# A change to a kernel

A Trainium2 kernel in raw Bass. Each change is traced through the code before it is run; then its result is given, and at the end why.

## The inputs

From the reference program:

~~~python
D_MODEL = 2048
BATCH = 1
SEQ = 256
DEPTH = 2
N_MIXERS = 2
N_MOBA = (DEPTH + 1) // 2
N_RET = DEPTH // 2
MOBA_HEAD_DIM = 128
MOBA_HEADS = D_MODEL // MOBA_HEAD_DIM
MOBA_BLOCK = 256
MOBA_TOPK = 3
MOBA_Q_CHUNK = 32
ROPE_THETA = 10000.0
RET_HEADS = max(4, D_MODEL // 256)
RET_QK_DIM = D_MODEL // RET_HEADS
RET_V_DIM = 2 * D_MODEL // RET_HEADS
RET_CHUNK = 256
GN_EPS = 1e-5
FFN_DIM = 256 * ((8 * D_MODEL // 3 + 255) // 256)
CONV_WIDTH = 3
LN_EPS = 1e-5
DEEPNORM_ALPHA = (2 * DEPTH) ** 0.25
DEEPNORM_BETA = (8 * DEPTH) ** -0.25
PAD_MULT = math.lcm(MOBA_BLOCK, RET_CHUNK, MOBA_Q_CHUNK)
kernel_name = "moba_retnet_convffn_deepnorm_hybrid"
_drawn_inputs = setup_inputs
def setup_inputs(seed: int = 0) -> dict:
    key = jax.random.key(seed)
    ks = jax.random.split(key, 14)
    D, F = D_MODEL, FFN_DIM
    nrm = lambda k, shape, scale: jax.random.normal(k, shape, jnp.float32) * scale
    return {
        "x": nrm(ks[0], (BATCH, SEQ, D), 1.0),
        "moba_wqkv": nrm(ks[1], (N_MOBA, D, 3 * D), D ** -0.5),
        "moba_wo": nrm(ks[2], (N_MOBA, D, D), D ** -0.5 * DEEPNORM_BETA),
        "ret_wq": nrm(ks[3], (N_RET, D, RET_HEADS * RET_QK_DIM), D ** -0.5),
        "ret_wk": nrm(ks[4], (N_RET, D, RET_HEADS * RET_QK_DIM), D ** -0.5),
        "ret_wv": nrm(ks[5], (N_RET, D, RET_HEADS * RET_V_DIM), D ** -0.5),
        "ret_wg": nrm(ks[6], (N_RET, D, RET_HEADS * RET_V_DIM), D ** -0.5),
        "ret_wo": nrm(ks[7], (N_RET, RET_HEADS * RET_V_DIM, D),
                      (RET_HEADS * RET_V_DIM) ** -0.5 * DEEPNORM_BETA),
        "ffn_w_in": nrm(ks[8], (DEPTH, D, 2 * F), D ** -0.5),
        "ffn_conv_w": nrm(ks[9], (DEPTH, CONV_WIDTH, 2 * F), CONV_WIDTH ** -0.5),
        "ffn_conv_b": nrm(ks[10], (DEPTH, 2 * F), 0.01),
        "ffn_w_out": nrm(ks[11], (DEPTH, F, D), F ** -0.5 * DEEPNORM_BETA),
        "ln_g": 1.0 + nrm(ks[12], (DEPTH, 2, D), 0.02),
        "ln_b": nrm(ks[13], (DEPTH, 2, D), 0.02),
    }
def setup_inputs(seed=0):
    import zlib
    import numpy as np
    out = dict(_drawn_inputs(seed))
    spreads = {}
    factors = {'ffn_conv_b': 8.0}
    for name, (base, spread) in spreads.items():
        noise = np.random.default_rng([zlib.crc32(name.encode()), seed]).standard_normal(out[name].shape)
        drawn = base * np.exp(spread * noise) if base else spread * noise
        out[name] = __import__('jax').numpy.asarray(drawn.astype(out[name].dtype))
    for name, factor in factors.items():
        out[name] = (out[name] * factor).astype(out[name].dtype)
    return out
~~~

## The kernel

This version passes the check below. Parts that the changes do not touch are left out, as marked.

~~~python
from contextlib import ExitStack
import concourse.bass as bass
import numpy as np
from concourse import mybir
F32 = mybir.dt.float32
F32R = mybir.dt.float32r
ALU = mybir.AluOpType
ACT = mybir.ActivationFunctionType
AX_X = mybir.AxisListType.X
P = 128
D = 2048
SEQ = 256
DEPTH = 2
TT = SEQ // P
KT = D // P
COLS = 512
CK = 2
CHUNK = CK * COLS
RING = 4
HEADS = D // P
GROUP = COLS // P
GROUPS = HEADS // GROUP
RHEADS = 8
RDK = D // RHEADS
F = 256 * ((8 * D // 3 + 255) // 256)
FT = F // P
FSTEPS = F // COLS
NBLK = D // COLS
ALPHA = float((2 * DEPTH) ** 0.25)
EPS = 1e-5
NEG = -3.0e38
PIECE = CK * P
PIECES = D // PIECE
# ... lines 34 to 37 left out
X_LOADS = [slice(0, PIECE), slice(PIECE, COLS)] + [slice(c, c + COLS) for c in range(COLS, D, COLS)]
STORES = [(0, slice(c, c + COLS)) for c in range(0, D, COLS)] + [
    (1, slice(c, c + COLS)) for c in range(0, D - COLS, COLS)] + [
    (1, slice(c, c + PIECE)) for c in range(D - COLS, D, PIECE)]
TOKENS, FEATURES = (0, 0), (32, 48)
SLOT = CHUNK + 64
AHEAD = 4
FIRST_DONE = [None, 1, 2, 3, 4]
XCH = KT // CK
RCH = 2 * D // P // CK
HCH = FT // CK
XQ, RQ = XCH // RING, RCH // RING
OQ = 2 * HCH // RING
Q_ATTN = 0
Q_ATTN_LOOP = Q_ATTN + XQ
Q_WO = Q_ATTN_LOOP + GROUPS * 3 * XQ - XQ
Q_FFN0 = Q_WO + NBLK * XQ + 1
Q_OUT0 = Q_FFN0 + 2 * FSTEPS * XQ - 1
Q_RET = Q_OUT0 + NBLK // 2 * OQ + 1
Q_RET_LOOP = Q_RET + 1
Q_RWO = Q_RET_LOOP + RHEADS * 3 * XQ - XQ
Q_FFN1 = Q_RWO + NBLK * RQ + 1
Q_OUT1 = Q_FFN1 + 2 * FSTEPS * XQ - 1
TURNS = Q_OUT1 + NBLK // 2 * OQ
EARLY_FROM = [None, (Q_WO + 2 * XQ, XCH), (Q_OUT0 + OQ, HCH + 12), (Q_RWO + 3 * RQ, RCH - 2 * RING),
              (Q_OUT1 + OQ, HCH + 6)]
LAST_CHUNK = [None, 2 * XCH, 2 * HCH, RCH, 2 * HCH - RING]
N_WO = GROUPS
N_FFN0 = N_WO + NBLK // 2
N_OUT0 = N_FFN0 + FSTEPS
N_RET = N_OUT0 + NBLK // 2
N_RWO = N_RET + RHEADS
N_FFN1 = N_RWO + NBLK // 2
N_OUT1 = N_FFN1 + FSTEPS
NB_OUT0 = N_WO + NBLK // 2
NB_RET = NB_OUT0 + NBLK // 2
NB_RWO = NB_RET + RHEADS
NB_OUT1 = NB_RWO + NBLK // 2
NC_FFN0 = GROUPS
NC_RET = NC_FFN0 + FSTEPS
NC_FFN1 = NC_RET + RHEADS
NEXT_TURN = [None, Q_FFN0, Q_RET, Q_FFN1, TURNS]
B_USED = [None, NB_OUT0, NB_RET, NB_OUT1, NB_OUT1 + NBLK // 2]
PART_BEFORE = [None, 0, NORMS, 2 * NORMS, 3 * NORMS]
UNIT_COLS = [(t, slice(n * COLS, (n + 1) * COLS)) for t, n in UNITS]
def position(i, early):
    return i if early is None or i < early else i + min((i - early) // 2, RING)
def early_position(stage, s):
    turn, first = EARLY_FROM[stage]
    return RING * turn + first + 3 * s + 2
def build_trunk(nc, x, weights, attn_tab, causal, ident_in, ret_tab, decay_tab, conv_in, ln_g, ln_b, out):
    with ExitStack() as ctx:
        def sb(name, shape, dt=F32):
            return ctx.enter_context(nc.sbuf_tensor(name, shape, dt))
        def sem(name):
            return ctx.enter_context(nc.semaphore(name))
        h = sb("h", [P, TT, D])
        x_parts = sb("x_parts", [P, KT, 2, SEQ], F32R)
        x_hi, x_lo = x_parts[:, :, 0], x_parts[:, :, 1]
        x_parts_at = nc.sbuf_base - 4 * KT * 2 * SEQ
        raw = sb("raw", [P, RING, CK, COLS])
        w_hi = sb("w_hi", [P, RING, SLOT], F32R)
# ... lines 100 to 106 stand in the diff
        gn_stats = sb("gn_stats", [P, TT, 6])
        gn_mv = sb("gn_mv", [P, TT, 2])
        gn_ve = sb("gn_ve", [P, TT])
        gn_rstd = sb("gn_rstd", [P, TT])
        neg_half = sb("neg_half", [P, TT])
        eps_tile = sb("eps_tile", [P, TT])
        row_max = sb("row_max", [P, TT])
        neg_max = sb("neg_max", [P, 2, TT])
        row_sum = sb("row_sum", [P, 2, TT])
        row_inv = sb("row_inv", [P, 2, TT])
        word = 4
        idle_tile = sb("idle_tile", [P, 3 * P], F32R)
        sb("align", [P, 32])
        arena = sb("arena", [P, 2 * FT * SEQ])
        arena_at = nc.sbuf_base - word * 2 * FT * SEQ
        side = sb("side", [P, 2 * D])
        side_at = nc.sbuf_base - word * 2 * D
        def views(start, *parts):
            size = word * (2 * FT * SEQ if start == arena_at else 2 * D)
            got, at = [], 0
            for name, shape, dt in parts:
                got.append(nc.alloc_sbuf_tensor_at(name, shape, dt, offset=start + at))
# ... lines 129 to 131 left out
        ln_gain, ln_bias = views(side_at, ("ln_gain", [P, D], F32), ("ln_bias", [P, D], F32))
        conv_u, conv_g, conv_v = views(side_at, ("conv_u", [P, 4, SEQ], F32), ("conv_g", [P, 4, SEQ], F32),
                                       ("conv_v", [P, 4, SEQ], F32))
        gate_tok = nc.alloc_sbuf_tensor_at("gate_tok", [P, TT, COLS], F32, offset=side_at + 2 * word * 4 * SEQ)
        rot_a, rot_b, decay_sb = views(side_at, ("rot_a", [P, 4, SEQ], F32), ("rot_b", [P, 4, SEQ], F32),
                                       ("decay_sb", [P, RHEADS, SEQ], F32))
        o_hi, o_lo, q_t, k_t, v_sb, arot_a, arot_b, acos, asin, mask, probs, probs_t = views(
            arena_at, ("o_hi", [P, HEADS, SEQ], F32R), ("o_lo", [P, HEADS, SEQ], F32R),
            ("q_t", [P, GROUP, SEQ], F32), ("k_t", [P, GROUP, SEQ], F32), ("v_sb", [P, TT, COLS], F32),
# ... lines 141 to 143 left out
        hid_hi, hid_lo = views(arena_at, ("hid_hi", [P, FT, SEQ], F32R), ("hid_lo", [P, FT, SEQ], F32R))
        y_hi, y_lo, qk_r, rv_hi, rv_lo, gate, gy, s_t, rcos, rsin = views(
            arena_at, ("y_hi", [P, 2 * KT, SEQ], F32R), ("y_lo", [P, 2 * KT, SEQ], F32R),
            ("qk_r", [P, 2, 2, SEQ], F32), ("rv_hi", [P, TT, COLS], F32R), ("rv_lo", [P, TT, COLS], F32R), ("gate", [P, TT, COLS], F32),
            ("gy", [P, TT, COLS], F32), ("s_t", [P, 3 * P], F32), ("rcos", [P, SEQ], F32),
            ("rsin", [P, SEQ], F32))
        s_hi, s_lo = views(side_at, ("s_hi", [P, 3 * P], F32R), ("s_lo", [P, 3 * P], F32R))
        def early_views(stage, hi_at, lo_at, start=arena_at):
            return [nc.alloc_sbuf_tensor_at(f"early_{n}{stage}", [P, RING, CK, COLS], F32R, offset=start + at)
# ... lines 153 to 156 left out
        acc_ab, acc_cm = [ctx.enter_context(nc.psum_tensor(n, [P, 4, COLS], F32)) for n in ("acc_ab", "acc_cm")]
        acc_a, acc_b, acc_c, mid = acc_ab[:, 0:2], acc_ab[:, 2:4], acc_cm[:, 0:2], acc_cm[:, 2:4]
        def parts(s, place):
            return [w[:, s, at:at + CHUNK].rearrange("p (k n) -> p k n", k=CK)
                    for w, at in zip((w_hi, w_lo), place)]
        def by_feature(acc):
            return acc.rearrange("p b (f n) -> p (b f) n", n=SEQ)
        def x_bank(p):
            return by_feature((mid, acc_c)[p // 2 % 2])[:, 2 * (p % 2):2 * (p % 2) + 2]
        def unit_bank(u):
            return (mid, acc_c)[u // 2 % 2][:, u % 2].rearrange("p (f n) -> p f n", n=P)
# ... lines 168 to 173 left out
        x_in = [sem(f"x_in{q}") for q in range(len(X_LOADS))]
        raw_in = [sem(f"raw_in{s}") for s in range(RING)]
        tables_in = sem("tables_in")
        conv_par_in = sem("conv_par_in")
        ident_in_sem = sem("ident_in_sem")
        ret_tables_in = sem("ret_tables_in")
        ln_params_in = sem("ln_params_in")
        out_stored = sem("out_stored")
        hi_ready = sem("hi_ready")
        lo_ready = sem("lo_ready")
        products = sem("products")
        first_tile = sem("first_tile")
        a_free, b_free, c_free = sem("a_free"), sem("b_free"), sem("c_free")
        x_turned, x_hi_done, x_ready = sem("x_turned"), sem("x_hi_done"), sem("x_ready")
        arot_part, arot_done = sem("arot_part"), sem("arot_done")
        scores, masked, maxed, neg_maxed = sem("scores"), sem("masked"), sem("maxed"), sem("neg_maxed")
        exps, inverted, normed = sem("exps"), sem("inverted"), sem("normed")
        p_turned, p_copied, o_done, o_hi_done, o_ready = (
            sem("p_turned"), sem("p_copied"), sem("o_done"), sem("o_hi_done"), sem("o_ready"))
        gate_turned = sem("gate_turned")
        conv_copied, conv_start, conv_tap, gelu_done, gated, hid_hi_done, hid_ready = (
            sem("conv_copied"), sem("conv_start"), sem("conv_tap"), sem("gelu_done"), sem("gated"), sem("hid_hi_done"),
            sem("hid_ready"))
        summed, ln_stat, ln_mean, ln_eps, ln_scale, ln_part, ln_done = (
            sem("summed"), sem("ln_stat"), sem("ln_mean"), sem("ln_eps"), sem("ln_scale"),
            sem("ln_part"), sem("ln_done"))
        rrot_part, rrot_done, rscores, decayed, y_done, gn_stat, gn_mean, gn_eps, gn_scale, gn_done = (
            sem("rrot_part"), sem("rrot_done"), sem("rscores"), sem("decayed"), sem("y_done"),
            sem("gn_stat"), sem("gn_mean"), sem("gn_eps"), sem("gn_scale"), sem("gn_done"))
        y_gated, y_turned, y_hi_done, y_ready = (
            sem("y_gated"), sem("y_turned"), sem("y_hi_done"), sem("y_ready"))
        half0_in, half0_hi, half0_ready = sem("half0_in"), sem("half0_hi"), sem("half0_ready")
# ... lines 206 to 211 stand in the diff
            engine.wait_ge(ln_done, NORMS * 3 + i + 1)
            engine.dma_start(out[t * P:(t + 1) * P, cols], h[:, t, cols]).then_inc(out_stored, 16)
        @block.sync
        def _(sp):
            def load(s, chunk):
                sp.dma_start(raw[:, s], weights[chunk]).then_inc(raw_in[s], 16)
            def load_x(q):
                c = X_LOADS[q]
                sp.dma_start(h[:, :, c], x[:, c].rearrange("(t p) n -> p t n", p=P)).then_inc(x_in[q], 16)
            def load_half(k, signal):
                sp.dma_start(raw[:, 0, k], weights[0, :, k]).then_inc(signal, 16)
            load_half(0, half0_in)
            load_x(0)
            load_half(1, raw_in[0])
            load_x(1)
            load(1, 1)
            load_x(2)
            load(2, 2)
            load_x(3)
            load(3, 3)
            load_x(4)
            with sp.Fori(0, TURNS - 1) as i:
                for s in range(RING):
                    sp.wait_ge(lo_ready, RING * i + (s + 1))
                    sp.dma_start(raw[:, s], weights[bass.ds(RING * i + (RING + s), 1)].rearrange(
                        "a p k n -> p (a k) n")).then_inc(raw_in[s], 16)
            for i in range(0, len(STORES), 2):
# ... lines 239 to 248 stand in the diff
                    pe.matmul(o, xh[:, kt + k, c], wl[:, k], start=False, stop=False, skip_group_check=True)
                    done = pe.matmul(o, xl[:, kt + k, c], wh[:, k], start=False, stop=True,
                                     skip_group_check=True)
                return done
            def multiply_feature(acc, slot, k, xh, xl, kt, first):
                wh, wl = parts(slot, FEATURES)
                for f in range(4):
                    o = by_feature(acc)[:, f]
                    c = slice(f * P, (f + 1) * P)
                    pe.matmul(o, wh[:, k, c], xh[:, kt, :], start=first and f % 2 == 0, stop=False,
                              skip_group_check=True)
                    pe.matmul(o, wh[:, k, c], xl[:, kt, :], start=False, stop=False, skip_group_check=True)
                    last = pe.matmul(o, wl[:, k, c], xh[:, kt, :], start=False, stop=True, skip_group_check=True)
                return last
            def multiply(acc, count, s, xh, xl, kt, feature_major, first, counts=1):
                pe.wait_ge(lo_ready, count)
                if feature_major:
                    for k in range(CK):
                        last = multiply_feature(acc, s, k, xh, xl, kt + k, first and k == 0)
                else:
                    for t in range(TT):
                        last = multiply_tile(acc, t, parts(s, TOKENS), xh, xl, kt, first)
                last.then_inc(products, counts)
            def product(turn, chunks, acc, free, used, xh, xl, feature_major, slots={}, ready=None, at=0,
                        early_at=None, held=None, first=0):
                if free is not None:
                    pe.wait_ge(free, used)
                hold = 0 if held is None else RING
                def count(s):
                    return RING * turn + position(at + s, early_at) + 1
                def counts(s):
                    return position(at + s + 1, early_at) - position(at + s, early_at)
                for s in range(chunks - hold):
                    if ready is not None:
                        pe.wait_ge(ready[0], ready[1](s))
                    multiply(acc, count(s), (at + s) % RING, xh, xl, CK * (first + s), feature_major,
                             first + s == 0, counts(s))
                    for step in slots.get(s, ()):
                        step()
                if hold:
                    for s in range(chunks - hold, chunks):
                        pe.wait_ge(lo_ready, count(s))
                        done = multiply_tile(acc, 0, parts((at + s) % RING, TOKENS), xh, xl, CK * s, False)
                    done.then_inc(first_tile, 1)
                    for s in range(chunks - hold, chunks):
                        multiply_tile(acc, 1, parts((at + s) % RING, TOKENS), xh, xl, CK * s,
                                      False).then_inc(products, counts(s))
                        for step in held.get(chunks - s, ()):
                            step()
            def last_product(turn, used):
                eh, el = early[4]
# ... lines 300 to 315 stand in the diff
                pe.wait_ge(lo_ready, RING * turn + (s % RING + 1))
                wh, wl = parts(s % RING, FEATURES)
                for k in range(CK):
                    for f in range(4):
                        c = slice(f * P, (f + 1) * P)
                        pe.matmul(acc[:, f], wh[:, k, c],
                                  x_parts[:, CK * s + k].rearrange("p a n -> p (a n)"),
                                  start=s == 0 and k == 0, stop=False, skip_group_check=True)
                        last = pe.matmul(acc[:, f, SEQ:2 * SEQ], wl[:, k, c], x_hi[:, CK * s + k, :],
                                         start=False, stop=True, skip_group_check=True)
                last.then_inc(products, 1)
            def wide_product(turn, acc, free, used, slots={}):
                pe.wait_ge(free, used)
                for s in range(XCH):
                    wide_multiply(acc, turn + s // RING, s)
                    for step in slots.get(s, ()):
                        step()
            def turn_tile(p, f, o):
                for t in range(TT):
                    k = CK * p + f
                    last = pe.transpose(o[:, t * P:(t + 1) * P], h[:, t, k * P:(k + 1) * P], ident[:])
                return last
            def turn_piece(p):
                pe.wait_ge(x_in[1 if p == 1 else 1 + p * PIECE // COLS], 16)
                if p >= 4:
                    pe.wait_ge(x_ready, p - 3)
                for f in range(CK):
                    last = turn_tile(p, f, x_bank(p)[:, f])
                last.then_inc(x_turned, 1)
            def idle_matmuls(count):
                for _ in range(count):
                    pe.matmul(acc_b[:, 1, 0:3 * P], idle_tile[:, 0:P], idle_tile[:], start=True, stop=True,
                              skip_group_check=True)
            def first_product():
# ... lines 350 to 353 left out
                turn_tile(0, 0, acc_b[:, 0]).then_inc(tile0_turned, 1)
# ... lines 355 to 360 left out
                pe.wait_ge(lo_ready, 1)
                pe.wait_ge(x_ready, 1)
                multiply_feature(acc_a, 0, 1, x_hi, x_lo, 1, False).then_inc(products, 1)
                turn_piece(2)
                slots = {s: [lambda p=s + 3: turn_piece(p)] for s in range(PIECES - 3)}
                product(Q_ATTN, XCH - 1, acc_a, None, None, x_hi, x_lo, True, slots, x_tiles(0), at=1, first=1)
            def turn_unit(stage, u):
# ... lines 368 to 371 left out
                for f in range(4):
                    last = pe.transpose(unit_bank(u)[:, f], h[:, t, n * COLS + f * P:n * COLS + (f + 1) * P],
                                        ident[:])
                last.then_inc(x_turned, 1)
            def held_units(stage):
                return {2: [lambda: turn_unit(stage, 0)], 1: [lambda: turn_unit(stage, 1)]}
            def early_product(stage, turn, used):
                turns = {(0, 2): 2, (0, 3): 3, (1, 1): 4, (1, 2): 5}
                eh, el = early[stage]
                pe.wait_ge(a_free, used)
                pe.wait_ge(lo_ready, early_position(stage, RING - 1) + 1)
                for t in range(TT):
                    for s in range(RING):
                        pe.wait_ge(x_ready, PIECES * stage + TT * t + s // 2 + 1)
                        multiply_tile(acc_a, t, (eh[:, s], el[:, s]), x_hi, x_lo, CK * s, s == 0)
                        if (t, s) in turns:
                            turn_unit(stage, turns[t, s])
                for s in range(RING):
                    kt = CK * (RING + s)
                    pe.wait_ge(lo_ready, RING * turn + s + 1)
                    for t in range(TT):
                        pe.wait_ge(x_ready, PIECES * stage + 4 + s // 2 * TT + t + 1)
                        last = multiply_tile(acc_a, t, parts(s, TOKENS), x_hi, x_lo, kt, False)
                        if s == 1 and t == 0:
                            turn_unit(stage, 7)
                    last.then_inc(products, 1)
# ... lines 398 to 404 left out
            def head_turn(g, i, free=None, count=None):
                hd = GROUP * g + i
                pe.wait_ge(normed, TT * hd + TT)
                if free is not None:
                    pe.wait_ge(free, count)
                for c in range(3):
                    last = pe.transpose(mid[:, 1, c * P:(c + 1) * P], probs[:, i % 2, c * P:(c + 1) * P], ident[:])
                last.then_inc(p_turned, 1)
            def head_values(g, i, free, count):
                hd = GROUP * g + i
                pe.wait_ge(p_copied, hd + 1)
                pe.wait_ge(c_free, g + 1)
                pe.wait_ge(free, count)
                c = slice(i * P, (i + 1) * P)
# ... lines 419 to 422 left out
            def group(g):
                turn = Q_ATTN_LOOP + 3 * XQ * g
                product(turn, XCH, acc_b, None, None, x_hi, x_lo, True)
                product(turn + XQ, XCH, acc_c, None, None, x_hi, x_lo, False, {
# ... lines 427 to 441 left out
            product(Q_WO + XQ, XCH, acc_b, b_free, N_WO, o_hi, o_lo, False)
            product(Q_WO + 2 * XQ, XCH, acc_a, a_free, N_WO + 1, o_hi, o_lo, False)
            product(Q_WO + 2 * XQ, XCH, acc_b, b_free, N_WO + 1, o_hi, o_lo, False, at=XCH, early_at=EARLY_FROM[1][1],
                    held=held_units(1))
            def ffn(layer, q_in, n_in, nc_in, q_out, n_out, nb_out, last):
                stage = 2 * layer + 1
                early_product(stage, q_in, n_in)
                def turn_gate():
                    pe.wait_ge(conv_copied, 2 * FSTEPS * layer + 1)
                    for f in range(4):
                        for t in range(TT):
                            done = pe.transpose(by_feature(acc_b)[:, f, t * P:(t + 1) * P],
                                                gate_tok[:, t, f * P:(f + 1) * P], ident[:])
                    done.then_inc(gate_turned, 1)
                wide_product(q_in + 1, acc_cm, c_free, nc_in, {0: [turn_gate]})
# ... lines 457 to 472 left out
            def retention_scores(hd):
                pe.wait_ge(rrot_done, 2 * hd + 2)
                for m in range(TT):
                    for d in range(2):
                        last = pe.matmul(mid[:, 0, m * SEQ:SEQ + m * P], qk_r[:, 1, d, m * P:(m + 1) * P],
                                         qk_r[:, 0, d, m * P:SEQ], start=d == 0, stop=d == 1,
                                         skip_group_check=True)
                last.then_inc(rscores, 1)
            def retention_values(hd):
                pe.wait_ge(s_ready, hd + 1)
                pe.wait_ge(a_free, N_RET + hd + 1)
                for o, c, t, first in ((1, 0, 0, True), (0, 1, 0, True), (0, 2, 1, False)):
# ... lines 485 to 487 left out
                    last = pe.matmul(mid[:, o], s_lo[:, c], rv_hi[:, t], start=False, stop=True,
                                     skip_group_check=True)
                last.then_inc(y_done, 1)
            def retention_turn(hd):
                pe.wait_ge(y_gated, hd + 1)
                o = by_feature(mid)
                for f in range(4):
                    for t in range(TT):
                        last = pe.transpose(o[:, f, t * P:(t + 1) * P], gy[:, t, f * P:(f + 1) * P], ident[:])
                last.then_inc(y_turned, 1)
# ... lines 498 to 516 left out
        def _(act):
            def copy(o, i):
                return act.activation(o, i, ACT.Copy)
            def round_chunk(turn, at, slot, place):
                act.wait_ge(raw_in[at % RING], 16 * (turn + at // RING) + 16)
                copy(parts(slot, place)[0], raw[:, at % RING]).then_inc(hi_ready, 1)
            def stream(turn, chunks, slots={}, behind={}, place=TOKENS, then=TOKENS, at=0, early_at=None):
                for s in range(chunks):
                    act.wait_ge(products, RING * turn + position(at + s, early_at) + 1)
# ... lines 526 to 538 left out
            def load_ln_params(stage, n):
                c = slice(n * COLS, (n + 1) * COLS)
                act.dma_start(ln_gain[:, c], ln_g[stage - 1, c].partition_broadcast(P)).then_inc(ln_params_in, 16)
                act.dma_start(ln_bias[:, c], ln_b[stage - 1, c].partition_broadcast(P)).then_inc(ln_params_in, 16)
            def ln_slots(stage, first):
                return {first + 2 * n: [lambda n=n: load_ln_params(stage, n)] for n in range(NBLK)}
            def round_x(p):
                act.wait_ge(x_turned, p + 1)
                copy(x_hi[:, CK * p:CK * p + CK], x_bank(p)).then_inc(x_hi_done, 1)
# ... lines 548 to 553 left out
            def early_stream(stage, turn, last):
                units = {1: [0], 2: [1], 3: [2, 3, 4, 5]}
                for s in range(RING):
                    held = LAST_CHUNK[stage] - RING + s
                    act.wait_ge(products, RING * EARLY_FROM[stage][0] + position(held, EARLY_FROM[stage][1]) + 1)
# ... lines 559 to 565 left out
            copy(parts(0, FEATURES)[0][:, 0], raw[:, 0, 0]).then_inc(half0_hi, 1)
            act.wait_ge(tile0_turned, 1)
            copy(x_hi[:, 0], acc_b[:, 0, 0:SEQ]).then_inc(tile0_hi, 1)
# ... lines 569 to 571 left out
            copy(parts(0, FEATURES)[0][:, 1], raw[:, 0, 1]).then_inc(hi_ready, 1)
# ... lines 573 to 585 left out
            def values_copy(dst, acc, free):
                copy(dst[:], acc).then_inc(free, 1)
# ... lines 588 to 618 left out
            def conv_first_part(acc):
                copy(conv_u[:], acc[:, :, 0:SEQ]).then_inc(conv_copied, 1)
# ... lines 621 to 627 left out
            def ffn(layer, q_in, n_in, nc_in, q_out, last):
# ... lines 629 to 632 left out
                def gate_feature():
                    act.wait_ge(gate_turned, layer + 1)
                    copy(conv_u[:], by_feature(acc_b)).then_inc(a_free, 1)
                def gate_start(i):
                    conv_last_tap(layer, 4 * i, a_free, n_in + i, conv_g)
                def gelu(i):
                    act.wait_ge(conv_tap, 16 * (FSTEPS * layer + i) + 8)
# ... lines 640 to 642 left out
                def round_hidden(i):
                    act.wait_ge(gated, FSTEPS * layer + i + 1)
                    copy(hid_hi[:, bass.ds(4 * i, 4), :], conv_v[:]).then_inc(hid_hi_done, 1)
# ... lines 646 to 661 left out
                def hidden_done():
                    act.wait_ge(hid_ready, FSTEPS * (layer + 1))
# ... lines 664 to 676 left out
            def make_gate():
                act.activation(gate[:], acc_c, ACT.Silu).then_inc(c_free, 1)
# ... lines 679 to 707 left out
        def _(pool):
            def ln_rsqrt(n):
                for t in range(TT):
                    pool.wait_ge(ln_mean, TT * n + t + 1)
                    pool.tensor_tensor(ln_ve[:, t:t + 1], ln_mv[:, t, 1:2], eps_tile[:, t:t + 1],
                                       ALU.add).then_inc(ln_eps, 1)
# ... lines 714 to 722 left out
            with pool.Fori(0, RHEADS) as hd:
                pool.wait_ge(gn_mean, TT * hd + TT)
                pool.tensor_tensor(gn_ve[:], gn_mv[:, :, 1], eps_tile[:], ALU.add).then_inc(gn_eps, 1)
# ... lines 726 to 730 left out
        def _(dve):
            def split_chunk(turn, at, slot, place):
                dve.wait_ge(hi_ready, RING * turn + at + 1)
                wh, wl = parts(slot, place)
                dve.tensor_tensor(wl, raw[:, at % RING], wh.bitcast(F32), ALU.subtract).then_inc(lo_ready, 1)
            def stream(turn, chunks, slots={}, behind={}, place=TOKENS, then=TOKENS, at=0, early_at=None):
                for s in range(chunks):
                    dve.wait_ge(products, RING * turn + position(at + s, early_at) + 1)
                    for step in slots.get(s, ()):
                        step()
                    split_chunk(turn, position(at + s + RING, early_at), (at + s) % RING,
                                place if s + RING < chunks else then)
                    for step in behind.get(s, ()):
                        step()
            def split_early(stage, s):
                at = early_position(stage, s)
                dve.wait_ge(hi_ready, at + 1)
                eh, el = early[stage]
                dve.tensor_tensor(el[:, s], raw[:, at % RING], eh[:, s].bitcast(F32),
                                  ALU.subtract).then_inc(lo_ready, 1)
            def early_slots(stage, at):
                return {EARLY_FROM[stage][1] - at + 2 * s + 1 - RING: [lambda s=s: split_early(stage, s)]
                        for s in range(RING)}
            def low_x(p):
                dve.wait_ge(x_hi_done, p + 1)
                c = slice(CK * p, CK * p + CK)
                dve.tensor_tensor(x_lo[:, c], x_bank(p), x_hi[:, c].bitcast(F32),
                                  ALU.subtract).then_inc(x_ready, 1)
            def low_unit(stage, u):
                t, n = UNITS[u]
                dve.wait_ge(x_hi_done, PIECES * stage + u + 1)
                k, c = slice(4 * n, 4 * n + 4), slice(t * P, (t + 1) * P)
                dve.tensor_tensor(x_lo[:, k, c], unit_bank(u), x_hi[:, k, c].bitcast(F32),
                                  ALU.subtract).then_inc(x_ready, 1)
            def low_part(o, a, hi, signal):
                dve.tensor_tensor(o, a, hi.bitcast(F32), ALU.subtract).then_inc(signal, 1)
            wh, wl = parts(0, FEATURES)
            dve.wait_ge(half0_hi, 1)
            low_part(wl[:, 0], raw[:, 0, 0], wh[:, 0], half0_ready)
            dve.wait_ge(tile0_hi, 1)
            low_part(x_lo[:, 0], acc_b[:, 0, 0:SEQ], x_hi[:, 0], tile0_ready)
# ... lines 772 to 774 left out
            low_part(wl[:, 1], raw[:, 0, 1], wh[:, 1], lo_ready)
# ... lines 776 to 778 left out
            def rotate(occ, acc, free, used, dst):
                if isinstance(occ, int) and occ == 0:
                    dve.wait_ge(tables_in, 48)
                p4 = by_feature(acc)
                cb = acos[:].unsqueeze(1).broadcast_to([P, GROUP, SEQ])
                sb_ = asin[:].unsqueeze(1).broadcast_to([P, GROUP, SEQ])
                dve.tensor_tensor(arot_a[:], p4, cb, ALU.mult).then_inc(arot_part, 1)
                dve.tensor_tensor(arot_b[0:64], p4[64:128], sb_[64:128], ALU.mult).then_inc(arot_part, 1)
                dve.tensor_tensor(arot_b[64:128], p4[0:64], sb_[0:64], ALU.mult).then_inc(free, 1)
                dve.wait_ge(arot_part, 2 * occ + 2)
                dve.wait_ge(free, used + 1)
                dve.tensor_tensor(dst[:], arot_a[:], arot_b[:], ALU.add).then_inc(arot_done, 1)
            def head_max(g, i):
# ... lines 792 to 794 left out
                dve.tensor_tensor(both, both, mask[:].unsqueeze(1).broadcast_to([P, 2, P]),
                                  ALU.add).then_inc(masked, 1)
# ... lines 797 to 800 left out
                dve.tensor_scalar(neg_max[:, i % 2], row_max[:], -float(P) ** -0.5, None,
                                  ALU.mult).then_inc(neg_maxed, 1)
            def head_norm(g, i):
# ... lines 804 to 807 left out
                for t, c in ((0, slice(0, P)), (1, slice(P, 3 * P))):
                    dve.tensor_scalar(probs[:, i % 2, c], probs[:, i % 2, c], row_inv[:, i % 2, t:t + 1], None,
                                      ALU.mult).then_inc(normed, 1)
# ... lines 811 to 815 left out
            def group(g, then):
                turn = Q_ATTN_LOOP + 3 * XQ * g
                stream(turn, XCH, {
                    XCH - 1: [lambda: rotate(2 * g + 1, acc_b, b_free, g, k_t)]}, place=FEATURES, then=TOKENS)
# ... lines 820 to 827 left out
                        2: [lambda: head_max(g, 3)],
                        3: [lambda: head_norm(g, 3), lambda: head_low(g, 2)],
                        5: [lambda: head_low(g, 3)]}
            def residual(stage, n, acc, free, used):
                occ = NBLK * (stage - 1) + n
                for t, (signal) in ((0, summed), (1, free)):
                    c = h[:, t, bass.ds(COLS * n, COLS)]
                    dve.scalar_tensor_tensor(out=c, in0=c, scalar=ALPHA, in1=acc[:, t], op0=ALU.mult,
                                             op1=ALU.add).then_inc(signal, 1)
                dve.wait_ge(summed, occ + 1)
                dve.wait_ge(free, used + 1)
                for t in range(TT):
                    dve.bn_stats(ln_stats[:, t, bass.ds(n, 1), :].rearrange("p a s -> p (a s)"),
                                 h[:, t, bass.ds(COLS * n, COLS)]).then_inc(ln_stat, 1)
            def last_residual(stage, t, done, count, wait=True):
                c = slice(D - COLS, D)
                dve.wait_ge(done, count)
                dve.scalar_tensor_tensor(out=h[:, t, c], in0=h[:, t, c], scalar=ALPHA, in1=acc_b[:, t],
                                         op0=ALU.mult, op1=ALU.add).then_inc(b_free if t else summed, 1)
                if t == 0:
                    dve.wait_ge(summed, NBLK * stage)
                else:
# ... lines 850 to 856 stand in the diff
                dve.scalar_tensor_tensor(out=h[:, t, c], in0=h[:, t, c], scalar=ln_mv[:, t, 0:1],
                                         in1=ln_gain[:, c], op0=ALU.subtract, op1=ALU.mult).then_inc(ln_part, 1)
            def scale_shift(stage, part, t, c):
                dve.wait_ge(ln_part, PART_BEFORE[stage] + part + 1)
                if c.start == 0:
                    dve.wait_ge(ln_scale, TT * (stage - 1) + t + 1)
                dve.scalar_tensor_tensor(out=h[:, t, c], in0=h[:, t, c], scalar=ln_rstd[:, t:t + 1],
                                         in1=ln_bias[:, c], op0=ALU.mult, op1=ALU.add).then_inc(ln_done, 1)
            def layer_norm(stage, turn):
                def middle(u):
                    center(stage, u, *UNIT_COLS[u])
                def scaled(u):
                    scale_shift(stage, CENTERED.index(u), *UNIT_COLS[u])
                def low(u):
                    low_unit(stage, u)
                dve.wait_ge(ln_params_in, 32 * NBLK * stage)
                last_residual(stage, 0, first_tile, FIRST_DONE[stage])
                middle(0)
                middle(1)
                scaled(0)
                scaled(1)
                middle(4)
                low(0)
                last_residual(stage, 1, products, RING * turn, wait=False)
                low(1)
                dve.wait_ge(ln_mean, TT * stage)
                middle(2)
                middle(3)
                scaled(2)
                scaled(3)
                low(2)
                split_chunk(turn, 0, 0, TOKENS)
                low(3)
                middle(5)
                scaled(4)
                middle(6)
                scaled(5)
                low(4)
                split_chunk(turn, 1, 1, TOKENS)
                low(5)
                middle(7)
                scaled(6)
                scaled(7)
                split_chunk(turn, 2, 2, TOKENS)
                low(6)
# ... lines 902 to 916 stand in the diff
                   place=FEATURES, then=FEATURES)
            with dve.Fori(0, GROUPS - 1) as g:
                tail = group(g, FEATURES)
                tail[XCH - 1] = [lambda: rotate(2 * g + 2, acc_a, a_free, g + 1, q_t)]
                stream(Q_ATTN_LOOP + 2 * XQ + 3 * XQ * g, XCH, tail, place=FEATURES, then=FEATURES)
            tail = group(GROUPS - 1, TOKENS)
            tail[XCH - 1] = [lambda: residual(1, 0, acc_a, a_free, N_WO)]
            stream(Q_WO, XCH, tail)
            stream(Q_WO + XQ, XCH, {XCH - 1: [lambda: residual(1, 1, acc_b, b_free, N_WO)]})
            stream(Q_WO + 2 * XQ, 2 * XCH - RING, {XCH - 1: [lambda: residual(1, 2, acc_a, a_free, N_WO + 1)]},
                   early_slots(1, 0), early_at=EARLY_FROM[1][1])
            layer_norm(1, Q_FFN0)
            def conv_sum(acc, occ, free):
                dve.wait_ge(conv_copied, occ + 1)
                dve.tensor_tensor(conv_u[:], acc[:, :, SEQ:2 * SEQ], conv_u[:], ALU.add).then_inc(free, 1)
            def conv_taps(layer, occ, feature, dst):
                for column, shift in ((2, 1), (1, 2)):
                    for f in range(4):
                        par = conv_par[:, layer, bass.ds(feature + f, 1), column:column + 1]
                        if shift == 1:
                            dve.wait_ge(conv_start, 4 * occ + f + 1)
                        else:
                            dve.wait_ge(conv_tap, 8 * occ + f + 1)
                        dve.scalar_tensor_tensor(out=dst[:, f, shift:SEQ], in0=conv_u[:, f, 0:SEQ - shift],
                                                 scalar=par.rearrange("p a b -> p (a b)"), in1=dst[:, f, shift:SEQ],
                                                 op0=ALU.mult, op1=ALU.add).then_inc(conv_tap, 1)
            def ffn(layer, q_in, n_in, nc_in, q_out, n_out, nb_out, last):
                def gate_taps(i):
                    conv_taps(layer, 2 * (FSTEPS * layer + i), 4 * i, conv_g)
                def value_taps(i):
                    n = FSTEPS * layer + i
# ... lines 948 to 950 left out
                    dve.tensor_tensor(conv_v[:], conv_v[:], conv_g[:], ALU.mult).then_inc(gated, 1)
                def low_hidden(i):
                    n = FSTEPS * layer + i
                    dve.wait_ge(hid_hi_done, n + 1)
                    c = bass.ds(4 * i, 4)
                    dve.tensor_tensor(hid_lo[:, c, :], conv_v[:], hid_hi[:, c, :].bitcast(F32),
                                      ALU.subtract).then_inc(hid_ready, 1)
                def gate_sum(i):
                    return {XCH - 1: [lambda: conv_sum(acc_ab, 2 * (FSTEPS * layer + i), a_free)]}
                def value_block(i):
                    return {1: [lambda: gate_taps(i)],
                            XCH - 1: [lambda: conv_sum(acc_cm, 2 * (FSTEPS * layer + i) + 1, c_free)]}
# ... lines 963 to 965 left out
                stream(q_in + 1, XCH, {2: [lambda: gate_taps(0)], XCH - 1: [
                    lambda: conv_sum(acc_cm, 2 * FSTEPS * layer + 1, c_free)]}, place=FEATURES, then=FEATURES)
                stream(q_in + 1 + XQ, XCH, merged(behind_value(0), gate_sum(1)), place=FEATURES, then=FEATURES)
                with dve.Fori(0, FSTEPS - 2) as i:
# ... lines 970 to 973 left out
                stream(q_out - XQ, XCH, value_block(FSTEPS - 1), place=FEATURES, then=TOKENS)
                stage = 2 * layer + 2
                stream(q_out, HCH, merged(behind_value(FSTEPS - 1), {
                    HCH - 1: [lambda: residual(stage, 0, acc_a, a_free, n_out)]}))
                stream(q_out, HCH, {HCH - 1: [lambda: residual(stage, 1, acc_b, b_free, nb_out)]}, at=HCH)
                stream(q_out + OQ, HCH, {HCH - 1: [lambda: residual(stage, 2, acc_a, a_free, n_out + 1)]})
                if last:
                    stream(q_out + OQ, HCH - 2 * RING, behind=early_slots(4, HCH), at=HCH, early_at=EARLY_FROM[4][1])
                    last_layer_norm(stage)
                else:
                    stream(q_out + OQ, HCH - RING, behind=early_slots(2, HCH), at=HCH, early_at=EARLY_FROM[2][1])
                    layer_norm(stage, Q_RET)
            ffn(0, Q_FFN0, N_FFN0, NC_FFN0, Q_OUT0, N_OUT0, NB_OUT0, False)
            def rotate_qk(hd):
                if isinstance(hd, int) and hd == 0:
                    dve.wait_ge(ret_tables_in, 48)
                p4 = by_feature(acc_b)
                dve.tensor_tensor(rot_a[:], p4, rcos[:].unsqueeze(1).broadcast_to([P, 4, SEQ]),
                                  ALU.mult).then_inc(rrot_part, 1)
                dve.tensor_tensor(rot_b[:], p4, rsin[:].unsqueeze(1).broadcast_to([P, 4, SEQ]),
                                  ALU.mult).then_inc(b_free, 1)
                dve.wait_ge(rrot_part, hd + 1)
                dve.wait_ge(b_free, NB_RET + hd + 1)
# ... lines 997 to 999 left out
                dve.tensor_tensor(qk_r[:, :, 1], b[:, :, 0], a[:, :, 1], ALU.add).then_inc(rrot_done, 1)
            def decay_scores(hd):
                dve.wait_ge(rscores, hd + 1)
                for c in (slice(0, SEQ), slice(SEQ, 3 * P)):
                    width = c.stop - c.start
                    dve.scalar_tensor_tensor(
                        out=s_t[:, c], in0=mid[:, 0, c], scalar=float(RDK) ** -0.5,
                        in1=decay_sb[:, bass.ds(hd, 1), 0:width].rearrange("p a n -> p (a n)"),
                        op0=ALU.mult, op1=ALU.mult).then_inc(decayed, 1)
# ... lines 1009 to 1014 left out
            def group_stats(hd):
                dve.wait_ge(y_done, hd + 1)
                for t in range(TT):
                    dve.bn_stats(gn_stats[:, t], mid[:, 1 - t, :]).then_inc(gn_stat, 1)
                dve.wait_ge(gn_stat, TT * hd + TT)
            def group_mean(hd):
                for t in range(TT):
                    dve.bn_aggr(gn_mv[:, t], gn_stats[:, t]).then_inc(gn_mean, 1)
            def group_norm(hd):
                dve.wait_ge(gn_scale, hd + 1)
                for t in range(TT):
                    dve.tensor_scalar(gy[:, t], mid[:, 1 - t, :], gn_mv[:, t, 0:1], gn_rstd[:, t:t + 1],
                                      ALU.subtract, ALU.mult).then_inc(gn_done, 1)
            def gate_y(hd):
                dve.wait_ge(gn_done, TT * hd + TT)
                dve.wait_ge(c_free, NC_RET + hd + 1)
                dve.tensor_tensor(gy[:], gy[:], gate[:], ALU.mult).then_inc(y_gated, 1)
# ... lines 1032 to 1036 left out
            def retention_head(hd):
                turn = Q_RET_LOOP + 3 * XQ * hd
                stream(turn, XCH, {XCH - 1: [lambda: rotate_qk(hd)]}, place=FEATURES, then=TOKENS)
# ... lines 1040 to 1053 left out
            for n in range(1, NBLK - 1):
                stream(Q_RWO + n * RQ, RCH, {RCH - 1: [
                    lambda: residual(3, n, (acc_a, acc_b)[n % 2], (a_free, b_free)[n % 2],
                                     (N_RWO, NB_RWO)[n % 2] + n // 2)]})
            stream(Q_RWO + 3 * RQ, RCH - RING, behind=early_slots(3, 0), early_at=EARLY_FROM[3][1])
            layer_norm(3, Q_FFN1)
            ffn(1, Q_FFN1, N_FFN1, NC_FFN1, Q_OUT1, N_OUT1, NB_OUT1, True)
def column_blocks(w):
    rows, cols = w.shape
    return w.reshape(rows // (CK * P), CK, P, cols // COLS, COLS).transpose(3, 0, 2, 1, 4)
def weight_stream(inp):
# ... lines 1065 to 1082 left out
    parts = []
# ... lines 1084 to 1090 left out
    split = HCH - 2 * RING
    last = w_out[1][NBLK - 1]
    parts += with_early(list(w_out[1][:NBLK - 1]) + [last[:split], last[split + RING:]], 4, last[split:split + RING])
    return np.ascontiguousarray(np.concatenate(parts, axis=0))
# ... lines 1095 to 1128 left out
~~~

## The check

Each version is built for the chip and then run in the instruction-level simulator with its race detector on. The run must end, and the outputs must be finite and agree with the reference within bounds. A version can fail by a data race, a semaphore race, a deadlock, NaN or inf, wrong values, a read of memory that it has not written, or a refusal by the build. The simulator fills memory that was never written with NaN and refuses most reads of bytes that still belong to an earlier tile.

## Change 1, to the kernel above

~~~diff
--- before.py
+++ after.py
@@ -100,7 +100,7 @@
         w_lo = sb("w_lo", [P, RING, SLOT], F32R)
         conv_par = sb("conv_par", [P, DEPTH, 2 * FT, 4])
         ident = sb("ident", [P, P])
-        ln_stats = sb("ln_stats", [P, TT, NBLK, 6])
+        ln_stats = sb("ln_stats", [P, TT, NBLK + 1, 6])
         ln_mv = sb("ln_mv", [P, TT, 2])
         ln_ve = sb("ln_ve", [P, TT])
         ln_rstd = sb("ln_rstd", [P, TT])
@@ -206,6 +206,7 @@
         tile0_turned, tile0_hi, tile0_ready = sem("tile0_turned"), sem("tile0_hi"), sem("tile0_ready")
         rv_rounded, s_rounded, s_ready = sem("rv_rounded"), sem("s_rounded"), sem("s_ready")
         half_set, idle_set = sem("half_set"), sem("idle_set")
+        first_half, half_summed = sem("first_half"), sem("half_summed")
         block = ctx.enter_context(nc.Block())
         def store(engine, i):
             t, cols = STORES[i]
@@ -239,10 +240,10 @@
                 store(sp, i)
         @block.tensor
         def _(pe):
-            def multiply_tile(acc, t, weight_parts, xh, xl, kt, first):
-                o = acc[:, t]
+            def multiply_tile(acc, t, weight_parts, xh, xl, kt, first, cols=slice(0, COLS), bank=None):
+                o = acc[:, t if bank is None else bank, 0:cols.stop - cols.start]
                 c = slice(t * P, (t + 1) * P)
-                wh, wl = weight_parts
+                wh, wl = [w[:, :, cols] for w in weight_parts]
                 for k in range(CK):
                     pe.matmul(o, xh[:, kt + k, c], wh[:, k], start=first and k == 0, stop=False,
                               skip_group_check=True)
@@ -300,16 +301,21 @@
                 split = HCH - 2 * RING
                 def count(s):
                     return RING * turn + position(HCH + s, EARLY_FROM[4][1]) + 1
+                def held_pass(acc, t, cols, bank, first):
+                    for s in range(RING):
+                        multiply_tile(acc, t, (eh[:, s], el[:, s]), hid_hi, hid_lo, CK * (split + s), first and s == 0,
+                                      cols, bank)
+                    for s in range(RING):
+                        pe.wait_ge(lo_ready, count(split + s))
+                        done = multiply_tile(acc, t, parts((HCH + split + s) % RING, TOKENS), hid_hi, hid_lo,
+                                             CK * (split + RING + s), False, cols, bank)
+                    return done
                 product(turn, split, acc_b, b_free, used, hid_hi, hid_lo, False, at=HCH, early_at=EARLY_FROM[4][1])
                 pe.wait_ge(lo_ready, early_position(4, RING - 1) + 1)
-                for t in range(TT):
-                    for s in range(RING):
-                        done = multiply_tile(acc_b, t, (eh[:, s], el[:, s]), hid_hi, hid_lo, CK * (split + s), False)
-                    for s in range(RING):
-                        pe.wait_ge(lo_ready, count(split + s))
-                        done = multiply_tile(acc_b, t, parts((HCH + split + s) % RING, TOKENS), hid_hi, hid_lo,
-                                             CK * (split + RING + s), False)
-                    done.then_inc((first_tile, products)[t], (1, RING)[t])
+                held_pass(acc_b, 0, slice(0, COLS), 0, False).then_inc(first_tile, 1)
+                pe.wait_ge(c_free, NC_FFN1 + FSTEPS)
+                held_pass(acc_c, 1, slice(0, COLS // 2), 0, True).then_inc(first_half, 1)
+                held_pass(acc_c, 1, slice(COLS // 2, COLS), 1, True).then_inc(products, RING)
             def x_tiles(stage):
                 return (x_ready, lambda s: PIECES * stage + s + 2)
             def wide_multiply(acc, turn, s):
@@ -850,7 +856,7 @@
                     dve.wait_ge(b_free, B_USED[stage])
                 dve.bn_stats(ln_stats[:, t, NBLK - 1], h[:, t, c]).then_inc(ln_stat, 1)
                 dve.wait_ge(ln_stat, TT * NBLK * stage - 1 + t)
-                dve.bn_aggr(ln_mv[:, t], ln_stats[:, t].rearrange("p a s -> p (a s)")).then_inc(ln_mean, 1)
+                dve.bn_aggr(ln_mv[:, t], ln_stats[:, t, 0:NBLK].rearrange("p a s -> p (a s)")).then_inc(ln_mean, 1)
                 if wait:
                     dve.wait_ge(ln_mean, TT * (stage - 1) + t + 1)
             def center(stage, i, t, c):
@@ -902,15 +908,33 @@
                 low(7)
                 split_chunk(turn, 3, 3, TOKENS)
             def last_layer_norm(stage):
-                dve.wait_ge(ln_params_in, 32 * NBLK * stage)
-                for t, (done, count) in ((0, (first_tile, FIRST_DONE[stage])), (1, (products, RING * TURNS))):
+                def normalise(t):
                     mine = [i for i in range(len(STORES)) if STORES[i][0] == t]
-                    last_residual(stage, t, done, count)
                     center(stage, mine[0], *STORES[mine[0]])
                     for i in mine:
                         if i + 1 in mine:
                             center(stage, i + 1, *STORES[i + 1])
                         scale_shift(stage, i, *STORES[i])
+                last = slice(D - COLS, D)
+                def half_residual(n, done, count):
+                    c = slice(D - COLS + n * COLS // 2, D - COLS + (n + 1) * COLS // 2)
+                    dve.wait_ge(done, count)
+                    dve.tensor_tensor(h[:, 1, c], h[:, 1, c], acc_c[:, n, 0:COLS // 2], ALU.add).then_inc(half_summed, 1)
+                    dve.wait_ge(half_summed, n + 1)
+                    dve.bn_stats(ln_stats[:, 1, NBLK - 1 + n], h[:, 1, c]).then_inc(ln_stat, 1)
+                dve.wait_ge(products, RING * Q_OUT1 + RING * OQ + position(2 * HCH - 2 * RING, EARLY_FROM[4][1]))
+                dve.scalar_tensor_tensor(out=h[:, 1, last], in0=h[:, 1, last], scalar=ALPHA, in1=acc_b[:, 1],
+                                         op0=ALU.mult, op1=ALU.add).then_inc(b_free, 1)
+                dve.wait_ge(ln_params_in, 32 * NBLK * stage)
+                last_residual(stage, 0, first_tile, FIRST_DONE[stage])
+                normalise(0)
+                dve.wait_ge(b_free, B_USED[stage])
+                half_residual(0, first_half, 1)
+                half_residual(1, products, RING * TURNS)
+                dve.wait_ge(ln_stat, TT * NBLK * stage + 1)
+                dve.bn_aggr(ln_mv[:, 1], ln_stats[:, 1].rearrange("p a s -> p (a s)")).then_inc(ln_mean, 1)
+                dve.wait_ge(ln_mean, TT * stage)
+                normalise(1)
             def x_slots():
                 return {s: [lambda p=AHEAD + s: low_x(p)] for s in range(PIECES - AHEAD)}
             stream(Q_ATTN, XCH, {XCH - 1: [lambda: rotate(0, acc_a, a_free, 0, q_t)]}, behind=x_slots(),
~~~

### Trace

1. The diff, hunk by hunk.
- `ln_stats` grows from [P, 2, 4, 6] to [P, 2, 5, 6].
- New semaphores `first_half`, `half_summed`.
- `multiply_tile` gains `cols` and `bank`; the defaults give the old operands.
- `last_product`: tile 0 keeps `acc_b` bank 0. The last 8 chunks of tile 1 go to `acc_c` banks 0 and 1, 256 columns each, with a fresh `start`, behind a `c_free` wait.
- `last_residual`: `bn_aggr` reads entries `0:NBLK`.
- `last_layer_norm`: early read of `acc_b[:, 1]`, two `half_residual` calls, `bn_aggr` over 5 entries.

2. Constants. FT=44, FSTEPS=11, HCH=22, XQ=2, RQ=4, OQ=11, split=14. Q_WO=2+24-2=24, Q_FFN0=33, Q_OUT0=76, Q_RET=99, Q_RET_LOOP=100, Q_RWO=146, Q_FFN1=163, Q_OUT1=206, TURNS=228. `last_product` runs at turn 217, base 868, early point HCH+6=28.

3. The new `products` wait. `position(36, 28)` = 36+min(4,4) = 40, so the wait is 908. `product(turn, 14, acc_b, at=22)` increments by `counts(s)`: s=0 moves 890 to 891; s=7 adds position(30)-position(29) = 31-29 = 2; s=13 adds position(36)-position(35) = 40-38 = 2 and lands on 868+40 = 908. Is 908 skipped or met by another increment? The value goes 906, then 908, on the last matmul of s=13, and matmuls complete in program order (the Trainium skill, TensorE: Matmul & The Clock Gate). The closing +4 gives 912 = RING*TURNS. The wait is exact.

4. Early read of `acc_b[:, 1]`. `acc_b` is `acc_ab[:, 2:4]`; each index is 512 fp32, one 2 KiB bank. After 908 the tensor engine writes `acc_b[:, 0]` in `held_pass(acc_b, 0, ..., 0, False)`, then `acc_c`. Does it write `acc_b[:, 1]` again? No matmul after s=13 names it, and its last writer carried the increment to 908. The vector read is on a different bank from the running matmuls, so no collision. The partial sum covers chunks 0 to 13 of tile 1, and each `multiply_tile` ends on `stop=True`.

5. `h[:, 1, last]`, first write. Columns 1536:2048 of tile 1 were last written by stage 3's `scale_shift` and read by `turn_unit` transposes. Those transposes precede the matmul that reaches 908 on the tensor engine, and they follow the normalised data they transpose; the waits inside `turn_unit` are left out. The old `last_residual(stage, 1, ...)` touched the same bytes behind only a `products` wait and a `ln_mean` wait; the chain through 908 passes the same stage-3 transposes, which end long before turn 217.

6. `b_free`. The old tile 1 residual incremented it once, reaching `B_USED[4]` = NB_OUT1+2. The new `scalar_tensor_tensor` gives that single increment; `last_residual(stage, 0)` increments `summed`. NB_OUT1 = 6+2+8+2 = 18; `residual(4, 1)` gives 19, the new line gives 20. `dve.wait_ge(b_free, B_USED[stage])` orders the write before both halves. Could the earlier increment confuse the tensor engine's wait `b_free >= used`? That wait precedes the products counted in 908, so the increment comes after it.

7. Writes to `acc_c`. `NC_FFN1 + FSTEPS` = 4+11+8+11 = 34. In the FFN, `conv_sum(acc_cm, ..., c_free)` increments once per step, 11 times from 23, so 34 is the add that last reads `acc[:, :, SEQ:2*SEQ]`. The scalar read `conv_first_part` of `acc[:, :, 0:SEQ]` precedes it through `conv_copied`. Are there later readers of `acc_c`? `unit_bank` serves `layer_norm` and `early_product`, which stage 4 does not run; `last_product` holds no `turn_unit`. Both banks are free at 34.

8. Accumulation flags. Each half sits in its own bank, and `first and s == 0` with `k == 0` sets `start` on the first matmul only. The Trainium skill, PSUM — Partial Sum Buffer, says the flag clears written-bits over the whole bank on the quadrants the matmul writes, so two groups open at once in one bank and quadrant that both set it would clash; here bank 0 and bank 1 are separate, and all later matmuls accumulate in columns 0:256. Tile 0 continues in `acc_b[:, 0]` with bits set by s=0. Shapes: `wh[:, k]` is [128, 256] float32r, `o` is [128, 256] fp32.

9. Weight residency. The ring slots hold positions 40 to 43, the final turn; the vector `stream` of 14 chunks splits up to position(39)=43 and nothing refills them. The `early[4]` views are written once. Three passes read the same weights, behind `lo_ready` waits at count 868+position(36+s)+1 = 909 to 912. Chunk indices 14 to 21 match the old ones.

10. `half_residual`. n=0: columns 1536:1792, waits `first_half >= 1`, reads `acc_c[:, 0, 0:256]` while the tensor engine writes `acc_c[:, 1]`, another bank. n=1: columns 1792:2048, waits 912. One PSUM input each. The sum is ALPHA*h + chunks 0 to 13 + chunks 14 to 21. `half_summed >= n+1` orders each add before its `bn_stats`. `normalise(0)` touches tile 0 only.

11. `ln_stat`. Before stage 4: 24; three residuals give 30; tile 0 gives 31 = 2*4*4-1+0. The halves give 32 and 33, and the wait is 2*4*4+1 = 33. Entry 4 of tile 1 is written by n=1 before its only read; entry 4 of tile 0 is never read, since `0:NBLK` excludes it. Entry 3 of tile 1 was last read by stage 3's `bn_aggr`, whose `ln_mean` was waited at 6. The slice `ln_stats[:, t, 0:NBLK]` is 24 contiguous values. `ln_mean` reaches 7, then 8, as before, so `ln_rsqrt`, `ln_part` and `ln_done` counts are unchanged.

12. The five-entry `bn_aggr`. Tile 1 now merges three entries of 512 columns with two of 256. Each entry has 6 values. Does `bn_aggr` weight them by count? The Trainium skill does not say; it only names a parameter RAM for batchnorm statistics. Both cases can be sized. With weighting the result is exact. With equal weights, the two halves weigh 0.2 each instead of 0.125, and the others 0.2 instead of 0.25. The features are statistically alike, so a 256-column mean deviates by about sigma/16; the mean error is about sigma*sqrt(2*0.075²/256+3*0.05²/512) = 0.008 sigma, the variance error near 1%, on 128 output rows. The bounds are not given. This point stays open on the printed lines, which show no fault.

13. Deadlock. The tensor engine needs `c_free` 34 and `lo_ready` 912, both issued by the vector engine before `last_layer_norm`; the vector engine then only waits on tensor, scalar-DMA and pool signals that need nothing later from it, and on signals of its own earlier instructions.

14. Weighing. No race, miscount or unwritten read follows from the printed lines. The riskiest new access is the write to `acc_c`, closed by `pe.wait_ge(c_free, NC_FFN1 + FSTEPS)`; the early read of `acc_b[:, 1]` is closed by the exact wait at 908. The remaining risk is a small numeric error from unequal `bn_stats` groups. The forecast is a pass.

Verdict before the run: it passes the check (chance of passing: 77 in 100).

### Result

The version passed the check. It also gave the right result on a Trainium2 chip.

## Why change 1 passed

A near version failed with a data race:

~~~text
PsumBankConflict: PSUM bank conflict (core 0): DVE READ(acc_ab) and the earlier PE WRITE(acc_ab) both use PSUM bank 3, partitions 0-31, and nothing orders them: the earlier instruction is PE instruction #14288 and engine DVE is only synchronized with PE instructions through #14264.
Prior Instruction I-7936 :  PE Matmult out=[dt.float32@acc_ab_set+1792:[[2048, 128], [1, 256]]] in=[dt.float32r@early_hi4_90_set+3840:[[4096, 128], [1, 256]], dt.float32r@hid_lo_71_set+9088:[[11264, 128], [1, 128]]] start_tensor_calc=False stop_tensor_calc=True tile_size=(128, 128) tile_position=(0, 0) 
[cut]
~~~

From that version to this one (the hunks that bear on the fault; one other is left out):

~~~diff
--- before.py
+++ after.py
@@ -241,6 +241,6 @@
         @block.tensor
         def _(pe):
-            def multiply_tile(acc, t, weight_parts, xh, xl, kt, first, cols=slice(0, COLS)):
-                o = acc[:, t, cols]
+            def multiply_tile(acc, t, weight_parts, xh, xl, kt, first, cols=slice(0, COLS), bank=None):
+                o = acc[:, t if bank is None else bank, 0:cols.stop - cols.start]
                 c = slice(t * P, (t + 1) * P)
                 wh, wl = [w[:, :, cols] for w in weight_parts]
@@ -302,15 +302,19 @@
                 def count(s):
                     return RING * turn + position(HCH + s, EARLY_FROM[4][1]) + 1
+                def held_pass(acc, t, cols, bank, first):
+                    for s in range(RING):
+                        multiply_tile(acc, t, (eh[:, s], el[:, s]), hid_hi, hid_lo, CK * (split + s), first and s == 0,
+                                      cols, bank)
+                    for s in range(RING):
+                        pe.wait_ge(lo_ready, count(split + s))
+                        done = multiply_tile(acc, t, parts((HCH + split + s) % RING, TOKENS), hid_hi, hid_lo,
+                                             CK * (split + RING + s), False, cols, bank)
+                    return done
                 product(turn, split, acc_b, b_free, used, hid_hi, hid_lo, False, at=HCH, early_at=EARLY_FROM[4][1])
                 pe.wait_ge(lo_ready, early_position(4, RING - 1) + 1)
-                for t, cols, signal, step in ((0, slice(0, COLS), first_tile, 1), (1, slice(0, COLS // 2), first_half, 1),
-                                              (1, slice(COLS // 2, COLS), products, RING)):
-                    for s in range(RING):
-                        done = multiply_tile(acc_b, t, (eh[:, s], el[:, s]), hid_hi, hid_lo, CK * (split + s), False, cols)
-                    for s in range(RING):
-                        pe.wait_ge(lo_ready, count(split + s))
-                        done = multiply_tile(acc_b, t, parts((HCH + split + s) % RING, TOKENS), hid_hi, hid_lo,
-                                             CK * (split + RING + s), False, cols)
-                    done.then_inc(signal, step)
+                held_pass(acc_b, 0, slice(0, COLS), 0, False).then_inc(first_tile, 1)
+                pe.wait_ge(c_free, NC_FFN1 + FSTEPS)
+                held_pass(acc_c, 1, slice(0, COLS // 2), 0, True).then_inc(first_half, 1)
+                held_pass(acc_c, 1, slice(COLS // 2, COLS), 1, True).then_inc(products, RING)
             def x_tiles(stage):
                 return (x_ready, lambda s: PIECES * stage + s + 2)
@@ -913,14 +916,18 @@
                             center(stage, i + 1, *STORES[i + 1])
                         scale_shift(stage, i, *STORES[i])
+                last = slice(D - COLS, D)
                 def half_residual(n, done, count):
                     c = slice(D - COLS + n * COLS // 2, D - COLS + (n + 1) * COLS // 2)
                     dve.wait_ge(done, count)
-                    dve.scalar_tensor_tensor(out=h[:, 1, c], in0=h[:, 1, c], scalar=ALPHA,
-                                             in1=acc_b[:, 1, n * COLS // 2:(n + 1) * COLS // 2],
-                                             op0=ALU.mult, op1=ALU.add).then_inc(half_summed, 1)
+                    dve.tensor_tensor(h[:, 1, c], h[:, 1, c], acc_c[:, n, 0:COLS // 2], ALU.add).then_inc(half_summed, 1)
                     dve.wait_ge(half_summed, n + 1)
                     dve.bn_stats(ln_stats[:, 1, NBLK - 1 + n], h[:, 1, c]).then_inc(ln_stat, 1)
+                dve.wait_ge(products, RING * Q_OUT1 + RING * OQ + position(2 * HCH - 2 * RING, EARLY_FROM[4][1]))
+                dve.scalar_tensor_tensor(out=h[:, 1, last], in0=h[:, 1, last], scalar=ALPHA, in1=acc_b[:, 1],
+                                         op0=ALU.mult, op1=ALU.add).then_inc(b_free, 1)
+                dve.wait_ge(ln_params_in, 32 * NBLK * stage)
                 last_residual(stage, 0, first_tile, FIRST_DONE[stage])
                 normalise(0)
+                dve.wait_ge(b_free, B_USED[stage])
                 half_residual(0, first_half, 1)
                 half_residual(1, products, RING * TURNS)
~~~

The weakest place is `half_residual(0, first_half, 1)`: VectorE reads the first half of tile 1 while TensorE still writes the second. The Trainium skill, PSUM — Partial Sum Buffer, gives the rule: two engines in one bank and quadrant collide even on disjoint columns. The message agrees.

The near version kept both halves in `acc_b[:, 1]`, bank 3 of `acc_ab`. Its write I-7936 starts at 1792 = 3·512+256, the second half. `hid_lo` at 9088 = 35·256+128 is k-tile 35, tile 1, the last early chunk. #14288 lies 24 matmuls (4·2·3) after #14264, likely the one carrying `first_half`. The reader is not printed; it is likely `half_residual(0, ...)`. That version on a chip: not run.

Here `held_pass(acc_c, 1, slice(0, COLS // 2), 0, True)` and its twin with bank 1 give each half its own bank, and the read is `acc_c[:, n, 0:COLS // 2]`. `pe.wait_ge(c_free, NC_FFN1 + FSTEPS)`, at 34, frees those banks first. `acc_b[:, 1]` is still read, but behind `products` at 908, raised by its last writer. Before the change, the wait on `RING * TURNS` covered that bank. Both the simulator and the chip run gave the right result.

The trace in hindsight. The forecast was right. Step 10 decided it, placing the n=0 read on a bank other than the one being written; steps 3, 4 and 7 closed the waits at 908 and 34. No conclusion is found false. In step 5 the word "only" is too narrow: the old tile 1 residual also stood behind the `ln_params_in` wait and the waits of tile 0's pass, but the `products` wait it names is the one that matters there.

Step 14 ranked the write to `acc_c`, closed by the `c_free` wait, as the riskiest new access, while the near version broke on the sharing that step 10 excluded.

Left-out lines carried step 2 (the call with turn 217), step 5 (the waits in `turn_unit`) and step 7 (the middle `conv_sum` calls among the 11). The result settles step 12 as within bounds, in the simulator and on the chip; it does not show whether `bn_aggr` weights entries by count.

To carry over. When a matmul output is split by columns so that another engine can read one part early, check that the part being read and the part still being written lie in different PSUM banks (or quadrants). Then check that a newly borrowed bank is freed by a wait on its last reader.
